# A change to a kernel

A Trainium2 kernel in raw Bass. Each change is traced through the code before it is run; then its result is given, and at the end why.

## The inputs

From the reference program:

~~~python
D_MODEL = 1024
BATCH = 1
SEQ = 512
DEPTH = 2
A_HEADS = 4
A_DK = 128
A_DV = 128
A_KD = A_HEADS * A_DK
A_WIDTH = A_HEADS * A_DV
A_CHUNK = 64
B_Q_HEADS = 8
B_KV_HEADS = 2
B_HEAD_DIM = 64
B_WIDTH = B_Q_HEADS * B_HEAD_DIM
B_KV_WIDTH = B_KV_HEADS * B_HEAD_DIM
WINDOW = 128
ROPE_DIM = B_HEAD_DIM // 4
ROPE_THETA = 500000.0
AB_IN_WIDTH = 2 * A_KD + 2 * A_WIDTH + B_WIDTH + 2 * B_KV_WIDTH
AB_OUT_WIDTH = A_WIDTH + B_WIDTH
POOL_WINDOWS = (2, 4, 8, 16)
POOL_GROUPS = 4
POOL_GROUP = D_MODEL // POOL_GROUPS
D_FF = 2816
CONV_WIDTH = 3
N_EVEN = (DEPTH + 1) // 2
N_ODD = DEPTH // 2
ALPHA = (2.0 * DEPTH) ** 0.25
BETA = (8.0 * DEPTH) ** -0.25
LN_EPS = 1e-5
RMS_EPS = 1e-6
F32 = jnp.float32
CTX_LEN = 256
GRID_W = 64
N_EVEN_2 = (DEPTH + 1) // 2
N_ODD_2 = DEPTH // 2
N_MOD = 6
EPS = 1e-6
MIX_WIDTH = D_MODEL
FOURIER_WIDTH = MIX_WIDTH // 2
FOURIER_GROUPS = 4
FOURIER_GROUP_DIM = FOURIER_WIDTH // FOURIER_GROUPS
GLA_HEADS = 4
GLA_DV = GLA_VAL_WIDTH // GLA_HEADS
def setup_inputs(seed=0):
    out = dict(first_inputs(seed))
    for name, value in second_inputs(seed + 1).items():
        if name != "x":
            out[name + "_2"] = value
    return out
def setup_inputs(seed=0):
    import zlib
    import numpy as np
    out = dict(_drawn_inputs(seed))
    spreads = {}
    factors = {'hgrn_norm_g': 8.0,
     'attn_sinks': 8.0,
     'pool_scale': 8.0,
     'ffn_conv_b': 8.0,
     'g_norm_mix_2': 3.739,
     'g_norm_ffn_2': 3.175,
     'g_norm_final_2': 2.723,
     'g_gla_out_2': 7.183,
     'g_q_2': 8.0,
     'g_k_2': 8.0,
     'b_ffn_conv_2': 3.739}
    for name, (base, spread) in spreads.items():
        noise = np.random.default_rng([zlib.crc32(name.encode()), seed]).standard_normal(out[name].shape)
        drawn = base * np.exp(spread * noise) if base else spread * noise
        out[name] = __import__('jax').numpy.asarray(drawn.astype(out[name].dtype))
    for name, factor in factors.items():
        out[name] = (out[name] * factor).astype(out[name].dtype)
    return out
~~~

## The kernel

This version passes the check below. Parts that the changes do not touch are left out, as marked.

~~~python
from contextlib import ExitStack, contextmanager
import numpy as np
import concourse.bass as bass
from concourse import mybir
F32 = mybir.dt.float32
F32R = mybir.dt.float32r
I32 = mybir.dt.int32
U8 = mybir.dt.uint8
ALU = mybir.AluOpType
ACT = mybir.ActivationFunctionType
AX = mybir.AxisListType
P = 128
D = 1024
KD = D // P
CTX, LAT = 256, 512
TALL = CTX + LAT
CHUNK = 128
# ... lines 18 to 20 left out
FG = FT // 2
NMOD = 6 * KD
JW = 192
JOBS = 6 * D // JW
ROW_OF = {0: 0, 1: 0, 2: 1}
# ... lines 26 to 28 left out
LN_EPS, RMS_EPS, EPS = 1e-5, 1e-6, 1e-6
# ... lines 30 to 32 left out
LATS = slice(CTX, TALL)
# ... lines 34 to 43 left out
class Program:
# ... lines 45 to 50 left out
    def wait(self, engine, *tickets):
        due = []
        for t in tickets:
            if t is None:
                continue
            value = t.value
            if t.loop is not None and t.loop.closed:
                value += (t.loop.count - 1) * t.loop.strides.get(t.counter.name, 0)
            inside = t.loop is not None and not t.loop.closed
            key = (engine, t.counter.name, inside)
            if self.waited.get(key, -1) >= value:
                continue
            self.waited[key] = value
            if inside:
                value = self.engines[engine].snap(value + t.loop.index * t.loop.strides.get(t.counter.name, 0))
            due.append((t.counter.sem, value))
        for sem, value in due:
            self.engines[engine].wait_ge(sem, value)
    def previous(self, t):
        return Ticket(t.counter, t.value - t.loop.strides[t.counter.name], t.loop)
    def done(self, name, instruction, step=1):
# ... lines 72 to 77 left out
    def pe(self, instruction):
        return self.done("pe", instruction)
    def act(self, instruction):
        return self.done("act", instruction)
    def dve(self, instruction):
        return self.done("dve", instruction)
# ... lines 84 to 92 left out
        made = {k: c.value - start[k] for k, c in self.counters.items() if c.value != start[k]}
# ... lines 94 to 97 left out
class Kernel:
    def __init__(self, nc, ctx, ins, out):
# ... lines 100 to 102 left out
        self.loaded, self.low = [None, None], [None, None]
# ... lines 104 to 108 left out
        self.free_ps = [[], []]
# ... lines 110 to 116 left out
        self.ones = sb("ones", [P, P])
# ... lines 118 to 122 left out
        self.rstd = sb("rstd", [P, TALL])
        self.coef = sb("coef", [P, 4, 2, KD])
        self.c_act = sb("c_act", [P, 3 * KD])
        self.rows = nc.dram_tensor("mod_rows", (4, 2, 6 * D), F32, kind="Internal").ap()
        self.modulations_done = []
        self.columns_read = None
        self.tmp = [sb(f"tmp{i}", [P, LAT]) for i in range(2)]
        self.ps = ctx.enter_context(nc.psum_tensor("ps", [P, 8, BANK], F32))
        self.x_done = self.h_done = self.coef_read = self.bank_free = self.mods_made = self.rstd_free = None
        self.h_plain = [None] * KD
        self.x_tile, self.tmp_free = [None] * KD, [[], []]
    def col(self, name, i=0, n=1):
        at = SMALL[name][0] + i
        return self.small[:, at:at + n]
# ... lines 137 to 143 left out
        self.loaded[s] = p.done(f"w{s}", nc.sync.dma_start(self.w_raw[s][:, 0:kt * P], at), 16)
    def split_tile(self, s, kt):
        p, nc = self.p, self.nc
        raw, hi, lo = (t[s][:, 0:kt * P] for t in (self.w_raw, self.w_hi, self.w_lo))
        p.wait("act", self.loaded[s], self.free_hl[s])
# ... lines 149 to 156 left out
    def next_tmp(self):
        self.tmp_turn ^= 1
        return self.tmp_turn
# ... lines 160 to 171 left out
    table, at = {}, 0
# ... lines 173 to 186 left out
def segments(tokens):
    both = [(0, CTX, 0), (CTX, LAT, 1)]
    return both if tokens == TALL else both[1:]
class Stream:
    def __init__(self, k, name, first, count, hi, lo, tokens, ready=None):
        self.k, self.name, self.first, self.count, self.kt = k, name, first, count, ORDER[k.tile][2]
        self.hi, self.lo, self.tokens = hi, lo, tokens
        self.ready = list(k.h_ready[:self.kt]) if ready is None else ready
# ... lines 195 to 203 left out
    def product(self, s, low, ps):
        k, p, nc = self.k, self.k.p, self.k.nc
        p.wait("pe", low, *k.free_ps[s])
        wh = k.w_hi[s][:, 0:self.kt * P].rearrange("p (k n) -> p k n", n=P)
        wl = k.w_lo[s][:, 0:self.kt * P].rearrange("p (k n) -> p k n", n=P)
        for c in range(self.kt):
            if self.ready:
                p.wait("pe", self.ready[c])
# ... lines 212 to 216 left out
        self.ready = ()
# ... lines 218 to 222 left out
        ps = k.ps[:, 2 * s:2 * s + 2, :]
# ... lines 224 to 241 left out
        k.free_ps[s] = list(consume(n, s, ps, product))
# ... lines 243 to 279 left out
class Sums:
    def __init__(self, k, tokens, square):
        self.k, self.tokens, self.square, self.count = k, tokens, square, 0
    def add(self, f, written):
        k, p, nc = self.k, self.k.p, self.k.nc
        first, stop = self.count == 0, self.count == KD - 1
# ... lines 286 to 288 left out
        for t0, tn, bank in segments(self.tokens):
            value = k.x[:, f, t0:t0 + tn]
            i = k.next_tmp()
            if self.square:
                p.wait("act", written, *k.tmp_free[i])
                squared = p.act(nc.scalar.activation(k.tmp[i][:, 0:tn], value, ACT.Square))
                p.wait("pe", squared)
# ... lines 296 to 309 left out
class Modulations:
    def __init__(self, space, block, layer, first, count, vectors):
        k = space.k
        self.k, self.block, self.layer, self.first, self.count, self.vectors = k, block, layer, first, count, vectors
# ... lines 314 to 317 left out
        self.after = list(k.modulations_done)
    def fetch(self, j, s, *after):
        k, p = self.k, self.k.p
        first = (self.layer * JOBS) + self.first
# ... lines 322 to 332 left out
    def compute(self, j, s):
        k, p, nc = self.k, self.k.p, self.k.nc
        static = isinstance(j, int)
        p.wait("dve", self.kept[f"loaded{s}"], self.kept[f"stored{s}"], k.c_done if static else None)
        made = [None] * len(self.vectors)
# ... lines 338 to 346 left out
        self.made = made[-1]
        if not static or j + 2 < self.count:
            self.fetch(j + 2, s, self.made)
    def reduce(self, j, s):
# ... lines 351 to 355 left out
        summed = p.pe(last)
        p.wait("act", summed, self.kept[f"stored{s}"])
# ... lines 358 to 372 left out
class Stages(Kernel):
# ... lines 374 to 392 left out
    def columns_of(self, block, layer, vectors, f0, f1):
# ... lines 394 to 398 left out
        for v in range(nv):
            p.wait("sp", *self.modulations_done, self.rstd_free)
            loaded = p.done("turn", nc.sync.dma_start(turn[0:n, v, :], rows[ROW_OF[vectors[v]], f0:f1, :]), 16)
        p.wait("pe", loaded, self.columns_read)
# ... lines 403 to 405 left out
        self.rstd_free = turned = p.pe(last)
        p.wait("dve", turned, self.consts)
        bias = self.col("ada_b" if block == 0 else "mod_b", layer * NMOD + f0, n)
# ... lines 409 to 419 left out
        at = m * KD + f if isinstance(f, int) else f + m * KD
        at = slice(at, at + 1) if isinstance(at, int) else bass.ds(at, 1)
# ... lines 422 to 432 left out
    def residual(self, block, layer, m, tokens, gate=None):
        x_ready = self.x_done
        def consume(n, s, ps, product):
            p, nc = self.p, self.nc
            p.wait("dve", product, x_ready if isinstance(n, int) else None)
            for t0, tn, bank in segments(tokens):
# ... lines 439 to 442 left out
                done = p.dve(nc.vector.scalar_tensor_tensor(x, ps[:, bank, 0:tn], g, x, ALU.mult, ALU.add))
# ... lines 444 to 448 left out
    def reciprocal_root(self, r, total, width, eps, made):
        p, nc = self.p, self.nc
        p.wait("act", made, self.rstd_free)
        log = self.bank_free = p.act(nc.scalar.activation(r, total, ACT.Ln, scale=1.0 / width, bias=self.col(EPS_COL[eps])))
        p.wait("act", log)
        return p.act(nc.scalar.activation(r, r, ACT.Exp, scale=-0.5))
    def coefficients(self, block, layer, m, which, seg):
        p, nc = self.p, self.nc
        scale, shift = (self.mods1[:, layer, i * KD:(i + 1) * KD] if block == 0 else
# ... lines 458 to 464 left out
        made = p.dve(nc.vector.tensor_tensor(b, scale, self.col("ln_b", which * KD, KD), ALU.mult))
# ... lines 466 to 470 left out
    def modulated(self, f, t0, tn, xr, seg, made, plain=None):
# ... lines 472 to 475 left out
        p.wait("dve", made, *(self.tmp_free[i] if plain is None else ()))
# ... lines 477 to 483 left out
    def layer_norm(self, which, layer=None, m=None, plain=None):
        p, nc = self.p, self.nc
        t0, tn = CTX, LAT
        mean, r = self.mean[:, :], self.rstd[:, t0:t0 + tn]
        ready = self.coefficients(0, layer, m, which, 1) if m is not None else None
        self.add_sums()
        p.wait("act", self.sums.done)
        made = self.bank_free = p.act(nc.scalar.activation(mean, self.ps[:, 6, 0:tn], ACT.Copy, scale=1.0 / D))
# ... lines 492 to 497 left out
        rstd = self.reciprocal_root(r, self.ps[:, 6, 0:tn], D, LN_EPS, self.sums.done)
        self.sums = None
        p.wait("dve", rstd, ready)
        if m is not None:
            p.wait("pool", ready)
# ... lines 503 to 514 left out
        self.rstd_free = xr
        self.x_done = self.coef_read = self.x_tile[KD - 1]
    def modulate_first(self):
# ... lines 518 to 521 left out
        ready = p.dve(nc.vector.tensor_copy(b, self.mods1[:, 0, 0:KD]))
# ... lines 523 to 528 left out
    def rms_modulate(self, layer, m, gain, tokens):
        p, nc = self.p, self.nc
        for _, _, bank in segments(tokens):
            ready = self.coefficients(1, layer, m, gain, bank)
        self.add_sums()
        roots = {}
        for t0, tn, bank in segments(tokens):
# ... lines 536 to 538 left out
        for f in range(KD):
            for t0, tn, bank in segments(tokens):
# ... lines 541 to 543 left out
                p.wait("dve", roots[bank], ready, *self.tmp_free[i])
# ... lines 545 to 550 left out
        self.rstd_free = self.coef_read = self.h_done
    def ffn(self, block, layer, tokens, sums, hosting=None):
        p, nc = self.p, self.nc
        with ExitStack() as ctx:
# ... lines 555 to 561 left out
            cw, cb, parts = ("fcw", "fcb", 1) if block == 0 else ("cw2", "cb2", 2)
            base_w, base_b = SMALL[cw][0], SMALL[cb][0]
            down_done = self.h_done
            for half in range(2):
# ... lines 566 to 572 left out
                def bias(j, part):
                    at = base_b + layer * parts * FT + part * FT + half * FG
                    return self.small[:, at + j:at + j + 1] if isinstance(j, int) else self.small[:, bass.ds(j + at, 1)]
                def convolve(j, part, ps, product, kept):
# ... lines 577 to 579 left out
                    for t0, tn, bank in segments(tokens):
                        centre = next(tap for d, tap in shifts if d == 0)
                        first = p.act(nc.scalar.activation(out[:, t0:t0 + tn], ps[:, bank, 0:tn], ACT.Identity,
                                                           scale=taps(j, part, centre), bias=bias(j, part)))
                    last = first
                    for d, tap in shifts:
# ... lines 586 to 588 left out
                        for t0, tn, bank in segments(tokens):
                            lo, hi = max(d, 0), tn + min(d, 0)
                            o = out[:, t0 + lo:t0 + hi]
                            last = p.dve(nc.vector.scalar_tensor_tensor(o, ps[:, bank, lo - d:hi - d], taps(j, part, tap),
# ... lines 593 to 629 left out
                ready = [self.g_ready[0]] * (FG - 1) + [self.g_ready[1]]
# ... lines 631 to 647 left out
    def keep(self, dst, tokens, scale=1.0, func=ACT.Copy):
# ... lines 649 to 661 left out
    def decayed_products(self, steps, att, masks, q, k, combs, diagonal, units, made, zeroed):
        p, nc = self.p, self.nc
        W = combs[0].shape[1]
        reads = [None, None]
        def prepare(i):
            b, level, backward, mask = steps[i]
            comb = combs[i % 2]
            half = 1 << level
            v = lambda a: a.rearrange("p (n c) -> p n c", c=2 * half)
            bb, cc, qq, kk = v(b), v(comb), v(q), v(k)
            left, right = slice(0, half), slice(half, 2 * half)
            shape = [P, W // (2 * half), half]
            middle = half if backward else half - 1
            mid = bb[:, :, middle:middle + 1].to_broadcast(shape)
            p.wait("dve", made, reads[i % 2])
            p.dve(nc.vector.tensor_tensor(cc[:, :, left], mid, bb[:, :, left], ALU.subtract))
            ready = p.dve(nc.vector.tensor_tensor(cc[:, :, right], bb[:, :, right], mid, ALU.subtract))
            p.wait("act", ready)
            decays = p.act(nc.scalar.activation(comb, comb, ACT.Exp))
            p.wait("dve", decays)
            for side, factor in ((left, qq), (right, kk)) if backward else ((left, kk), (right, qq)):
                ready = p.dve(nc.vector.tensor_tensor(cc[:, :, side], cc[:, :, side], factor[:, :, side], ALU.mult))
            return comb, comb, mask, ready
        now = (*diagonal, made)
        for i in range(len(steps) + 1):
# ... lines 687 to 689 left out
            lhs, rhs, mask, ready = now
# ... lines 691 to 693 left out
    def load_masks(self, masks, name, att, after):
# ... lines 695 to 697 left out
        loaded = self.load(wide, self.ins[name], after)
        p.wait("pool", loaded)
# ... lines 700 to 702 left out
    def products_to(self, att, lhs, rhs, units, made, mask):
        p, nc = self.p, self.nc
        last = None
        for b0 in range(0, len(units), 8):
# ... lines 707 to 715 left out
            got = self.ps[:, 4 + 2 * pair:6 + 2 * pair, :].rearrange("p b (i t) -> p (b i) t", t=P)[:, 0:n, :]
# ... lines 717 to 719 left out
    def even_mixer1(self):
        p, nc, ins = self.p, self.nc, self.ins
        self.z_free = None
        NC = LAT // CHUNK
        with ExitStack() as ctx:
# ... lines 725 to 737 left out
            z_done = self.z_done
# ... lines 739 to 742 left out
    def hgrn(self, ins, z, v, z_done):
        p, nc = self.p, self.nc
        H, NC = 4, LAT // CHUNK
        W = H * LAT
        with ExitStack() as ctx:
# ... lines 748 to 759 left out
            loaded = self.load(reset[:, :], ins["reset1"])
            loaded, zeroed = self.load_masks(masks, "masks1", att, None)
# ... lines 762 to 764 left out
            p.wait("act", made, z_done)
# ... lines 766 to 774 left out
            p.wait("dve", z_done)
# ... lines 776 to 791 left out
            logs = p.act(nc.scalar.activation(f, f, ACT.Ln))
            p.wait("dve", logs, loaded)
            for h in range(H):
                at = slice(h * LAT, (h + 1) * LAT)
                summed = p.dve(nc.vector.tensor_tensor_scan(b[:, at], reset[:, :], f[:, at], 0.0, ALU.mult, ALU.add))
# ... lines 797 to 802 left out
            p.wait("dve", *reads, summed)
# ... lines 804 to 820 left out
            for c in range(NC - 1):
# ... lines 822 to 824 left out
                got = p.pe(last)
                p.wait("dve", got, zero)
# ... lines 827 to 840 left out
            for h in range(H):
# ... lines 842 to 845 left out
                squared = self.head_norm(o, 4 + h, P, RMS_EPS, copied, LAT)
                p.wait("dve", squared, copied)
# ... lines 848 to 855 left out
    def head_norm(self, value, bank, width, eps, made, tn):
        p, nc = self.p, self.nc
        i = self.next_tmp()
        t = self.tmp[i][:, 0:tn]
        p.wait("act", made, *self.tmp_free[i])
        squared = p.act(nc.scalar.activation(t, value, ACT.Square))
        p.wait("pe", squared, made)
        summed = p.pe(nc.tensor.matmul(self.ps[:, bank, 0:tn], self.ones[:, :], t, start=True, stop=True))
        self.tmp_free[i] = [summed]
        keep = self.bank_free
        rstd = self.reciprocal_root(self.rstd[:, 0:tn], self.ps[:, bank, 0:tn], width, eps, summed)
        self.bank_free = keep
        return rstd
    def transposes(self, dst, src, units, made):
        p, nc = self.p, self.nc
        for b0 in range(0, len(units), 8):
# ... lines 872 to 881 left out
            got = self.ps[:, 4 + 2 * pair:6 + 2 * pair, :].rearrange("p b (i t) -> p (b i) t", t=P)[:, 0:n, 0:rows_n]
            self.att_free[pair] = self.evicted = p.act(nc.scalar.activation(dst[:, b0:b0 + n, 0:rows_n], got, ACT.Copy))
        return last
    def window_attention(self, ins, z, zk, v, z_done):
        p, nc = self.p, self.nc
        NB, QT, NQ = LAT // P, 4, 8
        with ExitStack() as ctx:
# ... lines 889 to 891 left out
            sin, cos = sb("sin1", [P, LAT]), sb("cos1", [P, LAT])
            rot = sb("rot1", [P, 3, P])
# ... lines 894 to 896 left out
            pt = sb("probs1t", [P, 2 * NQ, P])
            m, rs, es = sb("wm", [P, NQ]), sb("wrs", [P, NQ]), sb("wes", [P, NQ])
# ... lines 899 to 901 left out
            loaded = self.load(pos_i[:, :], ins["positions"].to_broadcast([P, LAT]))
            p.wait("dve", loaded, self.h_done)
# ... lines 904 to 906 left out
            parts = [6.28125, 0.0019350051879882812, 3.0199159819e-07]
            for dst, quarter in ((sin, 0.0), (cos, 0.25)):
# ... lines 909 to 913 left out
                for part in parts:
                    p.wait("dve", made)
                    made = p.dve(nc.vector.scalar_tensor_tensor(dst[:, :], turns[:, :], -part, src[:, :], ALU.mult, ALU.add))
                    src = dst
                p.wait("dve", made)
                made = p.dve(nc.vector.tensor_scalar(dst[:, :], dst[:, :], quarter * TWO_PI, 3.1415925, ALU.add, ALU.min))
# ... lines 920 to 923 left out
            rotated, roped = [], None
            for j in range(QT + 1):
                x = z[:, 12 + j, :] if j < QT else zk[:, 0, :]
                bank = 4 + j % 2
                p.wait("pe", loaded, z_done, rotated[j - 2] if j > 1 else self.h_done)
                got = p.pe(nc.tensor.matmul(self.ps[:, bank, :], rot[:, 0, :], x, start=True, stop=True))
                p.wait("dve", got, tables, roped)
                made = p.dve(nc.vector.tensor_tensor(turns[:, :], self.ps[:, bank, :], sin[:, :], ALU.mult))
                rotated.append(made)
                made2 = p.dve(nc.vector.tensor_tensor(x, x, cos[:, :], ALU.mult))
                p.wait("dve", made2, made)
                roped = p.dve(nc.vector.tensor_tensor(x, x, turns[:, :], ALU.add))
            for g in range(2):
                p.wait("pe", roped, *rotated)
                got = p.pe(nc.tensor.matmul(self.ps[:, 4 + g, :], rot[:, 1 + g, :], zk[:, 0, :], start=True, stop=True))
                p.wait("act", got)
                keys = p.act(nc.scalar.activation(kk[:, g, :], self.ps[:, 4 + g, :], ACT.Copy))
            free = keys
            order = HEAD_ORDER
            for n in range(NB):
# ... lines 944 to 946 left out
                p.wait("pe", roped, free)
                for i, h in enumerate(order):
                    rows = slice((h % 2) * 64, (h % 2) * 64 + 64)
# ... lines 950 to 952 left out
                scored = p.pe(last)
                got = self.ps[:, 4:8, :].rearrange("p b (i k) -> p (b i) k", k=256)[:, :, 0:nk]
                sn = s[:, :, 0:nk]
                p.wait("dve", scored, free)
                made = p.dve(nc.vector.scalar_tensor_tensor(sn, got, 64 ** -0.5,
                             mask[:, m0:2 * P].unsqueeze(1).to_broadcast([P, NQ, nk]), ALU.mult, ALU.add))
                p.wait("dve", made)
                made = p.dve(nc.vector.tensor_reduce(m[:, :], sn, AX.X, ALU.max))
                p.wait("dve", made)
                made = p.dve(nc.vector.tensor_tensor(m[:, :], m[:, :], self.col("sinks", 0, NQ), ALU.max))
                p.wait("dve", made)
                p.dve(nc.vector.tensor_tensor(es[:, :], self.col("sinks", 0, NQ), m[:, :], ALU.subtract))
                made = p.dve(nc.vector.tensor_tensor(sn, sn, m[:, :].unsqueeze(2).to_broadcast([P, NQ, nk]), ALU.subtract))
                p.wait("act", made)
                p.act(nc.scalar.activation(es[:, :], es[:, :], ACT.Exp))
                made = p.act(nc.scalar.activation(sn, sn, ACT.Exp))
                p.wait("dve", made)
                made = p.dve(nc.vector.tensor_reduce(rs[:, :], sn, AX.X, ALU.add))
                p.wait("dve", made)
                made = p.dve(nc.vector.tensor_tensor(rs[:, :], rs[:, :], es[:, :], ALU.add))
                p.wait("dve", made)
                made = p.dve(nc.vector.reciprocal(rs[:, :], rs[:, :]))
                p.wait("dve", made)
                probs = p.dve(nc.vector.tensor_tensor(sn, sn, rs[:, :].unsqueeze(2).to_broadcast([P, NQ, nk]), ALU.mult))
                nkb = nk // P
                p.wait("pe", probs)
# ... lines 979 to 983 left out
                turned = p.pe(last)
                nu = NQ * nkb
                p.wait("act", turned)
                moved = p.act(nc.scalar.activation(pt[:, 0:nu, :],
                              self.ps[:, 4:4 + nu // 4, :].rearrange("p b (i t) -> p (b i) t", t=P), ACT.Copy))
                p.wait("pe", moved)
                for i, h in enumerate(order):
                    rows = slice((h % 2) * 64, (h % 2) * 64 + 64)
                    for j in range(nkb):
                        last = nc.tensor.matmul(self.ps[rows, 4, (h // 2) * P:(h // 2 + 1) * P],
                                                v[:, k0 // P + j, (h // 4) * 64:(h // 4) * 64 + 64], pt[:, i * nkb + j, :],
                                                start=j == 0, stop=j == nkb - 1)
                mixed = p.pe(last)
                p.wait("act", mixed)
# ... lines 998 to 1002 left out
    def pool_mixer(self, layer, which):
        p, nc, ins = self.p, self.nc, self.ins
        with ExitStack() as ctx:
            sb = lambda name, shape, dt=F32: ctx.enter_context(nc.sbuf_tensor(name, shape, dt))
            h, recip = sb("pool_h", [P, KD, LAT]), sb("pool_recip", [P, 4, LAT])
            gate, wins = sb("pool_gate", [P, KD]), [sb(f"pool_win{i}", [P, LAT]) for i in range(4)]
            loaded = self.load(recip[:, :, :], ins["recip"], self.x_done)
# ... lines 1010 to 1012 left out
            gated = p.dve(nc.vector.tensor_tensor(gate[:, :], self.mods1[:, layer, 2 * KD:3 * KD], self.col("pool_scale", 0, KD), ALU.mult))
            p.wait("dve", loaded, gated)
            self.sums = Sums(self, LAT, False)
            for f in range(KD):
# ... lines 1017 to 1019 left out
                for d in range(f // 2 + 1):
# ... lines 1021 to 1023 left out
                    p.dve(nc.vector.tensor_tensor(dst[:, w:], src[:, w:], src[:, 0:LAT - w], ALU.add))
# ... lines 1025 to 1031 left out
            for g in range(4):
                at = slice(2 * g, 2 * g + 2)
# ... lines 1034 to 1037 left out
    def even_mixer2(self):
        p, nc, ins = self.p, self.nc, self.ins
        T = TALL
        with ExitStack() as ctx:
            sb = lambda name, shape, dt=F32: ctx.enter_context(nc.sbuf_tensor(name, shape, dt))
            v = sb("v2", [P, T // P, 4 * P])
            z = sb("z2", [P, 9, T])
            with ExitStack() as inner:
                more = inner.enter_context(nc.sbuf_tensor("z2more", [P, 8, T], F32))
                self.z_free = self.h_done
                self.straight("in2", 0, 9, T, self.keep(z, T), act=4)
                self.straight("in2", 9, 8, T, self.keep(more, T), act=4)
                z_done = self.z_done
                for f in range(4):
                    units = [(slice(0, P), slice(t * P, (t + 1) * P)) for t in range(T // P)]
                    self.transposes(v[:, :, f * P:(f + 1) * P], more[:, f, :], units, z_done)
                self.z_free = self.evicted
                self.fourier(inner, more, z_done)
            self.gla(z, v)
            self.sums = Sums(self, T, True)
            self.straight("out2", 0, KD, T, self.residual(1, 0, 2, T), dve=4)
    def fourier(self, ctx, more, z_done):
        p, nc, ins = self.p, self.nc, self.ins
        sb = lambda name, shape, dt=F32: ctx.enter_context(nc.sbuf_tensor(name, shape, dt))
# ... lines 1062 to 1067 left out
        loaded = self.load(con[:, :, :, :], ins["dft_ctx"])
        done = None
        for g in range(4):
            p.wait("pe", loaded, z_done, done, self.att_free[0], self.att_free[1])
# ... lines 1072 to 1074 left out
            got = p.pe(last)
            p.wait("act", got, done)
            rows = p.act(nc.scalar.activation(a, self.ps[:, 4:7, :].rearrange("p b (i c) -> p (b i) c", c=2 * P), ACT.Copy))
            p.wait("pe", rows)
            for t0, tn, bank in segments(TALL):
# ... lines 1080 to 1086 left out
            got = p.pe(last)
            p.wait("act", got, done)
# ... lines 1089 to 1093 left out
    def gla(self, z, v):
        p, nc, ins = self.p, self.nc, self.ins
        T, H, NC = TALL, 4, TALL // CHUNK
        W = 2 * T
        with ExitStack() as ctx:
            sb = lambda name, shape, dt=F32: ctx.enter_context(nc.sbuf_tensor(name, shape, dt))
# ... lines 1100 to 1106 left out
            reset = sb("greset", [P, T])
            wg = self.tmp[0][0:16, :].rearrange("p (f c) -> p f c", c=P)
# ... lines 1109 to 1113 left out
            loaded, zeroed = self.load_masks(masks, "masks2", att, start)
# ... lines 1115 to 1118 left out
            for d in range(2):
                p.wait("pe", loaded, free, self.h_done)
                for f in range(2):
                    for t0, tn, bank in segments(T):
                        last = nc.tensor.matmul(self.ps[:, 4 + 2 * f + bank, 0:tn], wg[:, 2 * d + f, :],
                                                z[0:16, 8, t0:t0 + tn], start=True, stop=True)
                got = p.pe(last)
                p.wait("act", got, free)
                for f in range(2):
                    for t0, tn, bank in segments(T):
                        x = p.act(nc.scalar.activation(loga[:, f * T + t0:f * T + t0 + tn], self.ps[:, 4 + 2 * f + bank, 0:tn],
                                                       ACT.Identity, bias=self.col("bgate", 2 * d + f)))
# ... lines 1131 to 1134 left out
                made = p.act(nc.scalar.activation(e, e, ACT.Exp))
                p.wait("act", made)
                made2 = p.act(nc.scalar.activation(e, e, ACT.Ln, bias=1.0))
                p.wait("dve", made2)
# ... lines 1139 to 1143 left out
                p.wait("dve", made, loaded)
                for f in range(2):
                    at = slice(f * T, (f + 1) * T)
                    free = p.dve(nc.vector.tensor_tensor_scan(e[:, at], reset[:, :], loga[:, at], 0.0, ALU.mult, ALU.add))
                if d == 1:
# ... lines 1149 to 1153 left out
                    free = p.dve(nc.vector.tensor_tensor(total, n3(e)[:, :, CHUNK - 1:CHUNK], n3(loga[:, :])[:, :, CHUNK - 1:CHUNK], ALU.add))
                sums.append(free)
            units = [(slice((h % 2) * 64, (h % 2) * 64 + 64), slice((h // 2) * T + c * CHUNK, (h // 2) * T + (c + 1) * CHUNK))
# ... lines 1157 to 1160 left out
            turned = kd_t[1][:, :, :].rearrange("p n c -> p (n c)")
            reads = self.decayed_products(steps, att, masks, q, k, [turned, comb[:, :]], (comb, q, 2 * LEVELS), units, made, zeroed)
            v3 = lambda a: a.rearrange("p (n c) -> p n c", c=CHUNK)
            full = [(slice(0, P), slice(f * T + c * CHUNK, f * T + (c + 1) * CHUNK)) for f in range(2) for c in range(NC)]
# ... lines 1165 to 1170 left out
            made = p.act(nc.scalar.activation(comb[:, :], comb[:, :], ACT.Exp))
# ... lines 1172 to 1175 left out
            made = p.act(nc.scalar.activation(comb[:, :], e1, ACT.Exp))
# ... lines 1177 to 1180 left out
            f_done = p.act(nc.scalar.activation(e0, e0, ACT.Exp))
# ... lines 1182 to 1185 left out
            made = p.act(nc.scalar.activation(e1, e1, ACT.Exp))
            ends_e = p.act(nc.scalar.activation(ends[:, :, :], ends[:, :, :], ACT.Exp))
# ... lines 1188 to 1198 left out
            for n in range(NC - 1):
                for d in range(2):
# ... lines 1201 to 1203 left out
                    for h in range(H):
                        rows = slice((h % 2) * 64, (h % 2) * 64 + 64)
                        last = nc.tensor.matmul(self.ps[rows, bank, (h // 2) * P:(h // 2 + 1) * P],
                                                kd_t[d][:, (h // 2) * NC + c, rows], v[:, c, h * P:(h + 1) * P], start=True, stop=True)
                    got = p.pe(last)
                    p.wait("dve", got, stepped[d])
                    for f in range(2):
                        stepped[d] = p.dve(nc.vector.scalar_tensor_tensor(
                            state[:, d, f * NC + nxt, :], state[:, d, f * NC + c, :], ends[:, d, f * NC + c:f * NC + c + 1],
                            self.ps[:, bank, f * P:(f + 1) * P], ALU.mult, ALU.add))
            p.wait("pe", self.att_done, q_done, *stepped)
            free_o = [None, None]
            o = comb
            for h in range(H):
                rows = slice((h % 2) * 64, (h % 2) * 64 + 64)
                b0 = 4 + 2 * (h % 2)
                p.wait("pe", free_o[h % 2])
                for t0, tn, bank in segments(T):
                    for c in range(t0 // P, (t0 + tn) // P):
                        out = self.ps[:, b0 + bank, c * P - t0:(c + 1) * P - t0]
                        nc.tensor.matmul(out, v[:, c, h * P:(h + 1) * P], att[:, ((h % 2) * 2 + h // 2) * NC + c, :], start=True, stop=False)
                        cols = slice((h // 2) * T + c * CHUNK, (h // 2) * T + (c + 1) * CHUNK)
                        nc.tensor.matmul(out, state[rows, 0, (h // 2) * NC + c, :], e0[rows, cols], start=False, stop=False)
                        last = nc.tensor.matmul(out, state[rows, 1, (h // 2) * NC + c, :], e1[rows, cols], start=False, stop=True)
                got = p.pe(last)
                for t0, tn, bank in segments(T):
                    at = o[:, (h % 2) * T + t0:(h % 2) * T + t0 + tn]
                    p.wait("act", got, read, self.h_done)
                    copied = p.act(nc.scalar.activation(at, self.ps[:, b0 + bank, 0:tn], ACT.Copy))
                    rstd = self.head_norm(at, b0 + bank, P, EPS, copied, tn)
                    p.wait("dve", rstd)
                    made = p.dve(nc.vector.scalar_tensor_tensor(at, at, self.col("ggla", h), self.rstd[:, 0:tn], ALU.mult, ALU.mult))
                    self.rstd_free = made
                    gate = z[:, 4 + h, t0:t0 + tn]
                    p.wait("act", made)
                    silu = p.act(nc.scalar.activation(gate, gate, ACT.Silu))
                    p.wait("dve", silu)
                    made = p.dve(nc.vector.tensor_tensor(at, at, gate, ALU.mult))
                    self.h_done = self.split(4 + h, t0, tn, at, made)
                free_o[h % 2] = self.h_done
            self.att_free = [self.h_done, self.h_done]
    def attention(self):
        p, nc, ins = self.p, self.nc, self.ins
        T, NH, NKV, NT = TALL, 8, 2, LAT // P
        NS = T // P
        with ExitStack() as ctx:
            sb = lambda name, shape, dt=F32: ctx.enter_context(nc.sbuf_tensor(name, shape, dt))
            q, k = sb("aq", [P, NH, LAT]), sb("ak", [P, NKV, T])
            v = sb("av", [P, NS, NKV * P])
            cos, sin, rot = sb("acos", [P, LAT]), sb("asin", [P, LAT]), sb("arot", [P, P])
            s, pt = sb("ascores", [P, 2, NT, T]), sb("aprobs", [P, NS, LAT])
            nm, rs = sb("anm", [P, 2 * NT]), sb("ars", [P, 2 * NT])
            turned = sb("aturn", [P, LAT])
            o = sb("ao", [P, 2, LAT])
            self.z_free = self.h_done
            self.load(cos[:, :], ins["cos2"], self.h_done)
            self.load(sin[:, :], ins["sin2"])
            loaded = self.load(rot[:, :], ins["rot2"])
            self.straight("qkv", 0, 8, LAT, self.keep(q, LAT), act=2)
            self.straight("qkv", 8, 2, T, self.keep(k, T), act=4)
            vf = s[:, 0, 0:2, :]
            self.straight("qkv", 10, 2, T, self.keep(vf, T))
            z_done = self.z_done
            for f in range(2):
                units = [(slice(0, P), slice(t * P, (t + 1) * P)) for t in range(NS)]
# ... lines 1269 to 1321 stand in the diff
                    got = p.pe(last)
                    if j % 2:
# ... lines 1324 to 1340 stand in the diff
            self.free_ps = [[self.h_done], [self.h_done]]
            self.sums = Sums(self, LAT, True)
            self.straight("attout", 0, KD, LAT, self.residual(1, 1, 2, LAT), dve=2)
    def final_norm(self):
        p, nc = self.p, self.nc
        self.add_sums()
        rstd = self.reciprocal_root(self.rstd[:, LATS], self.ps[:, 6, 0:LAT], D, EPS, self.sums.done)
        p.wait("dve", rstd)
        for f in range(KD):
            x = self.x[:, f, LATS]
            made = p.dve(nc.vector.scalar_tensor_tensor(x, x, self.col("gfin", f), self.rstd[:, LATS], ALU.mult, ALU.mult))
            p.wait("sp", made)
            stored = p.done("store", nc.sync.dma_start(self.out[:, f, :], x), 16)
        p.wait("sp", stored)
def build(nc, ins, out):
    with ExitStack() as ctx:
        k = Stages(nc, ctx, ins, out)
        k.att_free, k.z_free = [None, None], None
        k.constants()
        k.condition_start()
        k.first_tiles()
        k.x_tile = [k.consts] * KD
        k.x_done = k.consts
        k.modulate_first()
        k.even_mixer1()
        k.layer_norm(0, 0, 3)
        half = JOBS // 2
        k.ffn(0, 0, LAT, Sums(k, LAT, False), [
            lambda space: Modulations(space, 0, 1, 0, half + 1, [0]),
            lambda space: Modulations(space, 1, 0, 0, KD, [1, 2]),
            lambda space: Modulations(space, 0, 1, half - 1, half + 1, [0]),
            lambda space: Modulations(space, 1, 0, KD, KD, [1, 2]),
            lambda: k.columns_of(0, 1, [0], 0, NMOD)])
        k.pool_mixer(1, 1)
        k.layer_norm(2, 1, 3)
        k.ffn(0, 1, LAT, Sums(k, LAT, False), [
            lambda space: Modulations(space, 1, 1, 0, half + 1, [1, 2]),
            lambda space: Modulations(space, 1, 0, 2 * KD, KD, [1, 2]),
            lambda space: Modulations(space, 1, 1, half - 1, half + 1, [2]),
            lambda space: Modulations(space, 1, 0, 3 * KD, KD, [1, 2]),
            lambda: (k.columns_of(1, 0, [1, 2], 0, NMOD), k.columns_of(1, 1, [1, 2], 0, 2 * KD),
                     k.columns_of(1, 1, [2], 2 * KD, NMOD))])
        k.layer_norm(3)
        k.sums = Sums(k, TALL, True)
        for f in range(KD):
            k.sums.add(f, k.x_tile[f])
# ... lines 1387 to 1395 left out
def shape_constants():
    c = {"ident": np.eye(P, dtype=np.float32)}
    s, t = np.meshgrid(np.arange(P), np.arange(P), indexing="ij")
    def level_masks(first, second):
        return [((s >> (l + 1)) == (t >> (l + 1))) & (((s >> l) & 1) == first) & (((t >> l) & 1) == second)
# ... lines 1401 to 1423 left out
    def dft(n):
        a = 2.0 * np.pi * (np.outer(np.arange(n), np.arange(n)) % n) / n
        return np.cos(a), np.sin(a)
# ... lines 1427 to 1432 left out
    r, col = np.meshgrid(np.arange(LAT // 64), np.arange(64), indexing="ij")
    ang = np.concatenate([r.reshape(-1, 1).astype(np.float32) * inv, col.reshape(-1, 1).astype(np.float32) * inv], -1)
    for name, fn in (("cos2", np.cos), ("sin2", np.sin)):
        c[name] = np.ascontiguousarray(np.concatenate([fn(ang), fn(ang)], 1).T.astype(np.float32))
# ... lines 1437 to 1441 left out
def tiles(w, pad=None):
    rows, cols = w.shape
    return w.reshape(rows // P, P, cols // P, P).transpose(2, 1, 0, 3).reshape(cols // P, P, (rows // P) * P)
def columns(a):
    return np.moveaxis(a.reshape(*a.shape[:-1], a.shape[-1] // P, P), -1, 0).reshape(P, -1)
def layout(inputs):
# ... lines 1448 to 1450 left out
    a["x"] = g["x"][0].T.reshape(KD, P, LAT).transpose(1, 0, 2)
    a["ctx"] = g["ctx_2"][0].T.reshape(KD, P, CTX).transpose(1, 0, 2)
    a["positions"] = g["positions"].reshape(1, LAT)
    parts = {
# ... lines 1455 to 1459 left out
        "ggla": columns(g["g_gla_out_2"]), "gq": columns(g["g_q_2"]), "gk": columns(g["g_k_2"]),
        "cw2": columns(g["w_ffn_conv_2"].reshape(2, 3, 2, F_FF).transpose(0, 2, 1, 3)),
        "cb2": columns(g["b_ffn_conv_2"]), "inv_freq": c["inv_freq"],
        "eps5": np.full((P, 1), LN_EPS, np.float32), "eps6": np.full((P, 1), EPS, np.float32),
        "sinks": np.broadcast_to(g["attn_sinks"][:, HEAD_ORDER], (P, 8)),
    }
    a["small"] = np.concatenate([parts[n] for n in SMALL], 1)
# ... lines 1467 to 1486 left out
def kernel(**inputs):
# ... lines 1488 to 1491 left out
    ins = {n: nc.dram_tensor(f"in_{n}", v.shape, mybir.dt.from_np(v.dtype), kind="ExternalInput").ap()
# ... lines 1493 to 1497 left out
~~~

## The check

Each version is built for the chip and then run in the instruction-level simulator with its race detector on. The run must end, and the outputs must be finite and agree with the reference within bounds. A version can fail by a data race, a semaphore race, a deadlock, NaN or inf, wrong values, a read of memory that it has not written, or a refusal by the build. The simulator fills memory that was never written with NaN and refuses most reads of bytes that still belong to an earlier tile. The race detector takes semaphore waits and drains, with what follows from them, as order. Queue order serves between TensorE's matmuls and transposes, except in the row-tile case below; on another engine it does not order a compute instruction's write after an earlier compute instruction's read, whatever the distance. It also counts as data races, when nothing orders them, two engines on one PSUM bank and 32-partition quadrant, reads included; two matmuls from different row tiles of one tiling mode into one bank and quadrant; and two Pool instructions in which different Q7 cores both read or both write the same 16 partitions, the cores being counted from each operand's start partition. A wait on an engine's compute instruction covers its earlier compute instructions. Most reads of SBUF or PSUM bytes last written under another tensor's name are refused, padding included.

## Change 1, to the kernel above

~~~diff
--- before.py
+++ after.py
@@ -1269,53 +1269,79 @@
                 self.transposes(v[:, :, f * P:(f + 1) * P], vf[:, f, :], units, z_done)
             z_done = self.evicted
             h_read = self.free_hl[1 - self.tile % 2]
+            parts = [(k[:, j, t0:t0 + tn], self.col("gk")) for j in range(NKV) for t0, tn, _ in segments(T)]
+            parts += [(q[:, h, :], self.col("gq")) for h in range(NH)]
+            places = [pt[:, :, :].rearrange("p j t -> p (j t)"), s[:, 1, :, :].rearrange("p t k -> p (t k)")]
+            roots, rooted, logs = [], [], [z_done] * 4
+            for i, (x, _) in enumerate(parts):
+                bank, tn = 4 + i % 4, x.shape[1]
+                root = places[i // 6][:, (i % 6) * LAT:(i % 6) * LAT + tn]
+                tmp_i = self.next_tmp()
+                t = self.tmp[tmp_i][:, 0:tn]
+                p.wait("act", z_done, *self.tmp_free[tmp_i])
+                squared = p.act(nc.scalar.activation(t, x, ACT.Square))
+                p.wait("pe", squared, logs[i % 4])
+                summed = p.pe(nc.tensor.matmul(self.ps[:, bank, 0:tn], self.ones[:, :], t, start=True, stop=True))
+                self.tmp_free[tmp_i] = [summed]
+                p.wait("act", summed)
+                logs[i % 4] = p.act(nc.scalar.activation(root, self.ps[:, bank, 0:tn], ACT.Ln, scale=1.0 / P, bias=self.col("eps6")))
+                roots.append(root)
+                if i % 6 == 5:
+                    p.wait("act", logs[i % 4])
+                    for root in roots[-6:]:
+                        rooted.append(p.act(nc.scalar.activation(root, root, ACT.Exp, scale=-0.5)))
+            rotated = [rooted[-1], rooted[-1]]
             roped = None
-            for j in range(NKV + NH):
-                x, gain = (k[:, j, :], self.col("gk")) if j < NKV else (q[:, j - NKV, :], self.col("gq"))
-                parts = [(t0, tn) for t0, tn, _ in segments(T)] if j < NKV else [(0, LAT)]
-                for t0, tn in parts:
-                    xs = x[:, t0:t0 + tn]
-                    rstd = self.head_norm(xs, 4 + j % 2, P, EPS, z_done, tn)
-                    p.wait("dve", rstd)
-                    normed = p.dve(nc.vector.scalar_tensor_tensor(xs, xs, gain, self.rstd[:, 0:tn], ALU.mult, ALU.mult))
-                    self.rstd_free = normed
-                    ready = normed
-                    if tn == LAT:
-                        p.wait("pe", normed, loaded, rs_free if j else None)
-                        got = p.pe(nc.tensor.matmul(self.ps[:, 6, :], rot[:, :], xs, start=True, stop=True))
-                        p.wait("dve", got, loaded, roped)
-                        made = rs_free = p.dve(nc.vector.tensor_tensor(turned[:, :], self.ps[:, 6, :], sin[:, :], ALU.mult))
-                        made2 = p.dve(nc.vector.tensor_tensor(xs, xs, cos[:, :], ALU.mult))
-                        p.wait("dve", made, made2)
-                        ready = roped = p.dve(nc.vector.tensor_tensor(xs, xs, turned[:, :], ALU.add))
-            free_s, free_pt = [None, None], None
-            free_bank = [ready, ready]
-            free_t = [ready, ready]
+            def prepare(i, b):
+                nonlocal roped
+                x, gain = parts[i]
+                p.wait("dve", rooted[i])
+                normed = p.dve(nc.vector.scalar_tensor_tensor(x, x, gain, roots[i], ALU.mult, ALU.mult))
+                if x.shape[1] != LAT:
+                    return normed
+                p.wait("pe", normed, loaded, rotated[b], free_o[b])
+                got = p.pe(nc.tensor.matmul(self.ps[:, 6 + b, :], rot[:, :], x, start=True, stop=True))
+                p.wait("dve", got, loaded, roped)
+                rotated[b] = p.dve(nc.vector.tensor_tensor(turned[:, :], self.ps[:, 6 + b, :], sin[:, :], ALU.mult))
+                own = p.dve(nc.vector.tensor_tensor(x, x, cos[:, :], ALU.mult))
+                p.wait("dve", rotated[b], own)
+                roped = p.dve(nc.vector.tensor_tensor(x, x, turned[:, :], ALU.add))
+                return roped
+            free_s, free_pt, free_o = [None, None], None, [None, None]
+            free_bank, free_t = [z_done, z_done], [logs[0], logs[1]]
+            first = len(parts) - NH
+            for i in range(first):
+                keys = prepare(i, i % 2)
+            queries = [prepare(first + h, h % 2) for h in range(2)] + [None] * (NH - 2)
+            probs = [None, None]
+            def scores(h, t):
+                sl, bank = h % 2, 2 * (t % 2)
+                p.wait("pe", keys, queries[h], free_bank[t % 2], *self.free_ps[t % 2])
+                for i in range(2):
+                    last = nc.tensor.matmul(self.ps[:, bank + i, 0:T // 2], q[:, h, t * P:(t + 1) * P],
+                                            k[:, h // 4, i * (T // 2):(i + 1) * (T // 2)], start=True, stop=True)
+                scored = p.pe(last)
+                got = self.ps[:, bank:bank + 2, 0:T // 2]
+                sc = s[:, sl, t, :]
+                at = slice(sl * NT + t, sl * NT + t + 1)
+                p.wait("dve", scored, free_s[sl], rooted[-1], roped)
+                made = p.dve(nc.vector.tensor_reduce(nm[:, at], got, AX.XY, ALU.max))
+                p.wait("dve", made)
+                made = p.dve(nc.vector.tensor_scalar(nm[:, at], nm[:, at], -(P ** -0.5), None, ALU.mult))
+                p.wait("act", made)
+                made = free_bank[t % 2] = p.act(nc.scalar.activation(sc.rearrange("p (i k) -> p i k", i=2), got, ACT.Exp,
+                                                scale=P ** -0.5, bias=nm[:, at], accum_out=rs[:, at]))
+                p.wait("dve", made)
+                made = p.dve(nc.vector.reciprocal(rs[:, at], rs[:, at]))
+                p.wait("dve", made)
+                probs[sl] = p.dve(nc.vector.tensor_scalar(sc, sc, rs[:, at], None, ALU.mult))
+            for t in range(NT):
+                scores(0, t)
             for h in range(NH):
                 sl = h % 2
-                for t in range(NT):
-                    bank = 2 * (t % 2)
-                    p.wait("pe", ready, free_bank[t % 2], *self.free_ps[t % 2])
-                    for i in range(2):
-                        last = nc.tensor.matmul(self.ps[:, bank + i, 0:T // 2], q[:, h, t * P:(t + 1) * P],
-                                                k[:, h // 4, i * (T // 2):(i + 1) * (T // 2)], start=True, stop=True)
-                    scored = p.pe(last)
-                    got = self.ps[:, bank:bank + 2, 0:T // 2]
-                    sc = s[:, sl, t, :]
-                    at = slice(sl * NT + t, sl * NT + t + 1)
-                    p.wait("dve", scored, free_s[sl])
-                    made = p.dve(nc.vector.tensor_reduce(nm[:, at], got, AX.XY, ALU.max))
-                    p.wait("dve", made)
-                    made = p.dve(nc.vector.tensor_scalar(nm[:, at], nm[:, at], -(P ** -0.5), None, ALU.mult))
-                    p.wait("act", made)
-                    made = free_bank[t % 2] = p.act(nc.scalar.activation(sc.rearrange("p (i k) -> p i k", i=2), got, ACT.Exp,
-                                                    scale=P ** -0.5, bias=nm[:, at], accum_out=rs[:, at]))
-                    p.wait("dve", made)
-                    made = p.dve(nc.vector.reciprocal(rs[:, at], rs[:, at]))
-                    p.wait("dve", made)
-                    probs = p.dve(nc.vector.tensor_scalar(sc, sc, rs[:, at], None, ALU.mult))
+                ready = probs[sl]
                 for j in range(NS):
-                    p.wait("pe", probs, free_t[j % 2])
+                    p.wait("pe", ready, free_t[j % 2])
                     for t in range(NT):
                         last = nc.tensor.matmul(self.ps[:, 4 + j % 2, t * P:(t + 1) * P], s[:, sl, t, j * P:(j + 1) * P],
                                                 self.ident[:, :], is_transpose=True, start=True, stop=True)
@@ -1324,17 +1350,19 @@
                         p.wait("dve", got, free_pt)
                         free_t[1] = p.dve(nc.vector.tensor_copy(pt[:, j, :], self.ps[:, 5, :]))
                     else:
-                        p.wait("act", got, free_pt)
+                        p.wait("act", got, free_pt, queries[min(h, 1)])
                         free_t[0] = p.act(nc.scalar.activation(pt[:, j, :], self.ps[:, 4, :], ACT.Copy))
+                    if h + 1 < NH and j < NT:
+                        scores(h + 1, j)
                 free_s[sl] = got
-                p.wait("pe", free_t[0], free_t[1], free_o[sl] if h > 1 else None)
+                if h + 2 < NH:
+                    queries[h + 2] = prepare(first + h + 2, sl)
+                p.wait("pe", free_t[0], free_t[1], free_o[sl], rotated[sl])
                 for j in range(NS):
                     last = nc.tensor.matmul(self.ps[:, 6 + sl, :], v[:, j, (h // 4) * P:(h // 4 + 1) * P], pt[:, j, :],
                                             start=j == 0, stop=j == NS - 1)
                 mixed = free_pt = p.pe(last)
-                p.wait("act", mixed, free_o[sl] if h > 1 else None, h_read)
-                if h == 0:
-                    free_o = [None, None]
+                p.wait("act", mixed, free_o[sl], h_read)
                 copied = p.act(nc.scalar.activation(o[:, sl, :], self.ps[:, 6 + sl, :], ACT.Copy))
                 free_o[sl] = self.h_done = self.split(h, CTX, LAT, o[:, sl, :], copied)
             self.att_free = [self.h_done, self.h_done]
~~~

### Trace

1. Hunk by hunk.
 - Old per-head loop (`head_norm` into `self.rstd`, rotation in bank 6) goes.
 - New root loop: 12 `parts`, banks 4 to 7, `self.tmp`, roots held in `pt` and `s[:, 1]`.
 - `prepare(i, b)`: gain, rotation in bank 6+b, `turned`.
 - `scores(h, t)`: banks 0-1 or 2-3, `nm`, `rs`, `s[:, sl, t]`.
 - Head loop: `scores(h + 1, j)` inside the transposes, `prepare` for head h+2 after them, extra waits on `queries` and `rotated`.
 - `free_o` is now created before the loop; the `h == 0` special case goes.

2. Shapes of the roots. T is 768, LAT 512, NKV 2, so `parts` is k0 ctx (256), k0 lat (512), k1 ctx, k1 lat, then q0 to q7: 12 entries, and `first` is 4. `pt` is [P, 6, 512], 3072 columns; `s[:, 1, :, :]` is 4 x 768, also 3072. `root = places[i // 6][:, (i % 6) * LAT:...]` puts roots 0 to 5 in `pt` and roots 6 to 11 in `s[:, 1]`. All fit. Part 4 is q0, part 5 is q1, part 6 is q2, part 11 is q7.

3. Root loop banks. i=0 uses bank 4, i=4 uses it again after `p.wait("pe", squared, logs[i % 4])`, which is the Ln of i=0. The last users are i=8, 9, 10, 11 on banks 4, 5, 6, 7. Initially `logs` is `z_done`, an ACT eviction that covers the earlier evictions. `tmp` alternates, with `self.tmp_free[tmp_i] = [summed]` before each reuse. `vf` lies in `s[:, 0]`, away from the roots.

4. Exp in place. At i=5 ACT waits for `logs[1]`, its own latest instruction, which covers the six Ln writes; Exp then runs over `roots[-6:]`. At i=11 it waits for `logs[3]`. `rooted` grows in the same order as `parts`, so `rooted[i]` belongs to `roots[i]`. The Squares of q and k precede those Exps on ACT, so DVE's in-place write after `p.wait("dve", rooted[i])` follows the read.

5. `prepare` for the keys. i=0 is 256 wide and returns `normed`. i=1 rotates in bank 7: PE waits `normed`, `loaded`, `rotated[1]`, the last root; DVE waits `got`, which follows `normed`, so the in-place `own` is ordered after both the DVE write and the PE read. `p.wait("dve", rotated[b], own)` precedes the add. The next `turned` write waits `roped`, so the earlier read is done. i=3 reuses bank 7 after `rotated[1]`. `keys` is i=3's `roped` and covers part 2 on the same engine. The name `free_o` is bound before the first call, and `nonlocal roped` has its binding in `attention`.

6. `scores(0, t)`. PE waits `free_bank[t % 2]` and `self.free_ps[t % 2]`; banks 2*(t%2) match the `ps` slices of `straight`. DVE reduces, ACT waits for the scaled maximum, then reads the same banks, so the two readers are ordered. `accum_out` is an ACT write, and the reciprocal waits for it. The next use of those banks waits for that Exp. `ACT.Exp` writes `s[:, 0, t]`, whose earlier reader was the transposes, drained by `z_done`.

7. Writes of `pt` over roots 0 to 5. At h=0, ACT writes j=0, 2, 4 after `queries[min(h, 1)]`, that is `queries[0]`. Root 4 was read in part 4, whose `roped` is `queries[0]`; roots 0 and 2 were read earlier. DVE writes j=1, 3, 5; root 5 was read in part 5, and DVE waited for `roped` in `scores(0, 0)`. So the `pt` roots are dead in time.

8. Are roots 6 to 11 in `s[:, 1]` also dead before that slot is written? At h=0 the loop runs `if h + 1 < NH and j < NT: scores(h + 1, j)` for j=0 to 3. This is head 1, `sl` = 1, `sc = s[:, 1, t, :]`. ACT writes Exp results over columns 0 to 767, then 768 to 1535, and so on to 3071, and DVE scales them in place. Only after the j loop comes `queries[h + 2] = prepare(first + h + 2, sl)`, which is `prepare(6, 0)`. Its line `scalar_tensor_tensor(x, x, gain, roots[i], ALU.mult, ALU.mult)` reads `roots[6]`, columns 0 to 511 of `s[:, 1]`. Those now hold head 1's probabilities for query tile 0, not q2's reciprocal root.

9. Does some earlier line consume `roots[6]`? The calls before the head loop are `prepare(0)` to `prepare(3)` and `prepare(4)`, `prepare(5)`. The gain multiplication exists only inside `prepare`. The waits on `rooted[-1]` and `roped` in `scores` order the overwrite after the Exp and after q1's rotation, but leave six roots unread. So q2 is multiplied by softmax probabilities. At h=1, `prepare(7)` reads columns 512 to 1023, again head 1's probabilities; at h=2 `prepare(8)` reads head 3's; likewise up to `prepare(11)` at h=5. Heads 2 to 7 get wrong queries. The values are finite and written, under the same tensor name.

10. Is the corrupted read also unordered? For `prepare(6)`, tile 0's scaling precedes later DVE self-waits in `scores(1, 1)`, so it is ordered. `prepare(10)` at h=4 reads columns 2048 to 2559, reaching tile 3 (from 2304), scaled by DVE in `scores(5, 3)`. Between them stands the j=5 `tensor_copy`, which waits for PE and not for that scaling. The Trainium skill's VectorE page says the drain does not make a same-engine read-after-write safe, but that one intervening DVE op removes the measured staleness. Whether the detector counts this pair is not settled by the stated rules.

11. Remaining places. Transposes into banks 4 and 5 begin after `logs[0]` and `logs[1]`, the last Ln reads there. Bank 6+sl: rotation waits `free_o[sl]`, the mixing matmul waits `rotated[sl]`. `ready = probs[sl]` is taken before `scores(h + 1)` changes the other slot. `free_s[sl] = got` is set before slot sl is scored again at h+1. All waits name tickets already issued, so no cycle appears. No new tensor is allocated. `self.rstd` keeps its older `rstd_free`, and nothing here touches it.

12. Weighing. The overwrite of roots 6 to 11 is certain on every schedule and damages six of eight heads with finite numbers. A query scaled by a probability in place of its reciprocal norm changes the logits greatly, given the `g_q_2` gain of 8. The DVE pair for part 10 could be reported as a race but has an intervening op. The forecast is wrong values, with a race as the lesser possibility.

Verdict before the run: it gives wrong values (chance of passing: 3 in 100).

### Result

The version failed with a data race.

~~~text
RaceCondition: Single-core race (core 0)
READ(ascores) without proper synchronization with prior op WRITE(ascores) which is DVE instruction #3065, but this READ is only synchronized with DVE instructions through #3064.
Prior Instruction I-15541 : DVE TensorScalarPtr wait:S[done_dve]>=3064 out=[dt.float32@ascores_set+5376:[[6144, 128], [1, 768]]] in=[dt.float32@ascores_set+5376:[[6144, 128], [1, 768]], dt.float32@ars_set+7:[[8, 128], [1, 1]]] op0=AluOpType.mult reverse0=False op1=AluOpType.bypass reverse1=False apply_transpose=False is_tensor_scalar_addr=False is_scalar_tensor_tensor=False is_tensor_tensor_scan=False negate_second_output=False  update:S[done_dve]++1
Current Instruction I-15556 : DVE TensorScalarPtr out=[dt.float32@aq_set+3072:[[4096, 128], [1, 512]]] in=[dt.float32@aq_set+3072:[[4096, 128], [1, 512]], dt.float32@small_set+517:[[882, 128], [1, 1]], dt.float32@ascores_set+5120:[[6144, 128], [1, 512]]] op0=AluOpType.mult reverse0=False op1=AluOpType.mult reverse1=False apply_transpose=False is_tensor_scalar_addr=False is_scalar_tensor_tensor=True is_tensor_tensor_scan=False negate_second_output=False  update:S[done_dve]++1
~~~

## Trying a fix

Steps 8 to 10 found this. DVE #3065 (I-15541) scales slot 1, tile 3 of `ascores`, from column 5376; I-15556 reads `roots[10]` from 5120 while normalising q6 (`aq` 3072). Every root must be consumed before `scores(1, 0)`; a wait alone would leave probabilities there.

~~~diff
--- before.py
+++ after.py
@@ -1293,12 +1293,14 @@
             rotated = [rooted[-1], rooted[-1]]
             roped = None
+            normed = []
+            for i, (x, gain) in enumerate(parts):
+                p.wait("dve", rooted[i])
+                normed.append(p.dve(nc.vector.scalar_tensor_tensor(x, x, gain, roots[i], ALU.mult, ALU.mult)))
             def prepare(i, b):
                 nonlocal roped
-                x, gain = parts[i]
-                p.wait("dve", rooted[i])
-                normed = p.dve(nc.vector.scalar_tensor_tensor(x, x, gain, roots[i], ALU.mult, ALU.mult))
+                x = parts[i][0]
                 if x.shape[1] != LAT:
-                    return normed
-                p.wait("pe", normed, loaded, rotated[b], free_o[b])
+                    return normed[i]
+                p.wait("pe", normed[i], loaded, rotated[b], free_o[b])
                 got = p.pe(nc.tensor.matmul(self.ps[:, 6 + b, :], rot[:, :], x, start=True, stop=True))
                 p.wait("dve", got, loaded, roped)
~~~

All twelve roots are read before the first `scores` call, and each later Exp waits for a later DVE instruction, so slot 1 is free when head 1 writes it. Rotations stay interleaved, PE still waits for the normalised part, and no tensor or bank is added. The remaining risk is a second fault in the last heads or after them, which the early stop hid; the repeated wait pattern makes that unlikely. Chance of passing: 88 in 100.

The patched version passed the check.

The pass confirms that moving the twelve normalisations ahead of all scores is enough for the simulator; the patched version was not run on a chip. The patch cures the fault and keeps the rotations interleaved, but gives up overlapping the normalisation of q2 to q7 with the head loop. "Every root must be consumed before `scores(1, 0)`" is too wide: that call overwrites only columns of `roots[6]` and `roots[7]`; tiles 1 to 3 take the rest of slot 1, and `roots[0]` to `roots[5]` lie in `pt`.

## Why change 1 failed

The rule is the check text's: off TensorE, only waits and drains, with what follows from them, make order. Here `p.wait` has nothing left to wait for at `rooted[i]`, because the DVE has already waited for a later ACT ticket. Before the change each part was normalised from `self.rstd` straight after its `head_norm`, ahead of every score, so no root ever lay in `s`.

On a chip heads 2 to 7 would get wrong queries (not run). The reported pair alone is likely harmless there: the VectorE page says one intervening DVE op removes the measured staleness, and `tensor_copy` for j=5 intervenes.

The trace in hindsight. Steps 8 and 9 found the cause, and step 10 the very pair of the message, `prepare(10)` against `scores(5, 3)`. Step 10 then went wrong: "Whether the detector counts this pair is not settled by the stated rules." It let a chip measurement, one intervening op, cast doubt on the checker. The check text takes "semaphore waits and drains, with what follows from them, as order"; the `tensor_copy` between them waits for PE only, and `p.wait("dve", rooted[i])` names only an older ACT ticket, so nothing covers the scaling. That was readable before the run.

Step 12 followed from it. It ranked wrong values first, though values are compared only after the run ends, and a race in the program's own fixed DVE order stops it earlier. The clobbered roots and the race are one defect, and both are absent from the patched version.

To carry over. When scratch data is parked in a buffer that a pipelined loop reuses, check that its last read precedes the reuse. If a VectorE read follows a write of the same bytes on that engine with no wait or drain covering the write, forecast the race before the wrong values, whatever compute op stands between.
